# A change to a kernel

A Trainium2 kernel in raw Bass. Each change is traced through the code before it is run; then its result is given, and at the end why.

## The inputs

From the reference program:

~~~python
D_MODEL = 1024
BATCH = 1
SEQ = 256
DEPTH = 2
HEAD_DIM = 64
ROPE_DIM = HEAD_DIM // 4
ROPE_THETA = 500000.0
Q_BLOCK = 128
LN_EPS = 1e-5
DIFF_HEADS = 4
NSA_HEADS = 8
NSA_KV_HEADS = 2
NSA_CMP_LEN = 32
NSA_CMP_STRIDE = 16
NSA_CMP_HIDDEN = 256
NSA_SEL_LEN = 64
NSA_TOPK = 8
NSA_WINDOW = 512
NSA_Q_BLOCK = 64
NSA_N_BRANCH = 3
NSA_BIG = 1e4
NEG = -1e30
FOX_HEADS = D_MODEL // HEAD_DIM
FOX_WIDTH = FOX_HEADS * HEAD_DIM
D_FF = 4 * D_MODEL
ALPHA = (2 * DEPTH) ** 0.25
BETA = (8 * DEPTH) ** -0.25
N_EVEN = (DEPTH + 1) // 2
N_ODD = DEPTH // 2
DIFF_QK = DIFF_HEADS * 2 * HEAD_DIM
DIFF_V = DIFF_HEADS * 2 * HEAD_DIM
NSA_Q = NSA_HEADS * HEAD_DIM
NSA_KV = NSA_KV_HEADS * HEAD_DIM
EVEN_SPLITS = (DIFF_QK, DIFF_QK, DIFF_V, NSA_Q, NSA_KV, NSA_KV, NSA_KV, NSA_KV, NSA_KV, NSA_KV, NSA_HEADS * NSA_N_BRANCH)
EVEN_COLS = sum(EVEN_SPLITS)
EVEN_MIX = DIFF_V + NSA_Q
ODD_SPLITS = (FOX_WIDTH, FOX_WIDTH, FOX_WIDTH, FOX_HEADS)
ODD_COLS = sum(ODD_SPLITS)
DEPTH_2 = 1
def setup_inputs(seed=0):
    out = dict(first_inputs(seed))
    for name, value in second_inputs(seed + 1).items():
        if name != "x":
            out[name + "_2"] = value
    return out
def setup_inputs(seed=0):
    import zlib
    import numpy as np
    out = dict(_drawn_inputs(seed))
    spreads = {}
    factors = {'diff_subln': 3.785,
     'nsa_pe': 3.171,
     'nsa_cmp_b1': 5.353,
     'norm1_g_2': 2.817,
     'attn_sink_2': 64.0}
    for name, (base, spread) in spreads.items():
        noise = np.random.default_rng([zlib.crc32(name.encode()), seed]).standard_normal(out[name].shape)
        drawn = base * np.exp(spread * noise) if base else spread * noise
        out[name] = __import__('jax').numpy.asarray(drawn.astype(out[name].dtype))
    for name, factor in factors.items():
        out[name] = (out[name] * factor).astype(out[name].dtype)
    return out
~~~

## The kernel

This version passes the check below. Parts that the changes do not touch are left out, as marked.

~~~python
from contextlib import ExitStack
import math
import numpy as np
import concourse.bass as bass
from concourse import mybir
F32 = mybir.dt.float32
I32 = mybir.dt.int32
ALU = mybir.AluOpType
ACT = mybir.ActivationFunctionType
AX = mybir.AxisListType.X
P = 128
D = 1024
T = 256
TT = T // P
KT = D // P
HD = 64
SLOT = 2048
RING = 8
# ... lines 19 to 23 left out
NCMP = (T - 32) // 16 + 1
# ... lines 25 to 27 left out
SCALE = HD ** -0.5
# ... lines 29 to 38 left out
FIRST = {}
_n = 0
for _name, _count in SECTIONS:
    FIRST[_name] = _n
# ... lines 43 to 66 left out
        for row, n in KINDS[kind]:
# ... lines 68 to 154 left out
KEYS_AT = 5
KV_ROPE_AT = 7
ROPE_AT = (12, 16)
def group_units(g):
    return [u for u, unit in enumerate(UNITS) if unit[6] == g]
def build(nc, d_stream, d_params, d_consts, d_pool, d_x, d_ctx, d_gain, d_bias, d_ada, d_bada, d_final, d_out):
    with ExitStack() as ctx:
        def sb(name, shape, dt=F32):
            return ctx.enter_context(nc.sbuf_tensor(name, shape, dt))
        def sem(name):
            return ctx.enter_context(nc.semaphore(name))
# ... lines 166 to 171 left out
        xT = sb("xT", [P, KT, T])
# ... lines 173 to 177 left out
        vec = sb("vec_rows", [P, 4, D])
# ... lines 179 to 182 left out
        gate3 = sb("gate3", [P, TT, 24])
# ... lines 184 to 192 left out
        ps = ctx.enter_context(nc.psum_tensor("ps", [P, 8, 512], F32))
        s_full = [sem(f"slot_full{i}") for i in range(RING)]
        s_used = sem("chunks_used")
# ... lines 196 to 201 left out
        s_vecA = sem("vecA_loaded")
        s_vecB = sem("vecB_loaded")
# ... lines 204 to 219 left out
        s_projsb = sem("proj_sbuf")
# ... lines 221 to 236 left out
        s_cmpsb = sem("cmp_kv_sbuf")
        s_crot = sem("cmp_rotated")
# ... lines 239 to 256 left out
        s_odone = sem("outs_taken")
        s_coef = sem("group_factors_ready")
        s_ptaken = sem("groups_scaled")
        s_pmix = sem("group_rows_by_pool")
# ... lines 261 to 267 stand in the diff
        s_normed = sem("norms_done")
        s_relu = sem("mlp_relu")
        s_hT = sem("mlp_hidden")
        s_acc = sem("mlp_added")
# ... lines 272 to 319 left out
        def windows(tiles, g):
            row = tiles[:, g, :]
            return bass.AP(row.tensor, row.offset, [row.ap[0], (2, 16), (16, NCMP)])
        def C(name, p=P):
            a, w = CONST_AT[name]
            return con[0:p, a:a + w]
        def R(name, p=P):
            a, w = PARAM_AT[name]
            return par[0:p, a:a + w]
# ... lines 329 to 361 left out
        kcraw = qk[:, 28, 0:2 * NCMP]
# ... lines 363 to 366 left out
        kctmp = qk[:, 28, 64:64 + 2 * NCMP]
# ... lines 368 to 385 left out
                    qk[:, 16:24, :].rearrange("p a b -> p (a b)"), mix[:].rearrange("p t f -> p (t f)")]
        mod_slot = [w.rearrange("p (k n) -> p k n", k=4) for w in mod_slot]
        mod_sum = pairs[:].rearrange("p a b -> p (a b)")
        kvraw = qk[:, 18:20, :]
# ... lines 390 to 395 stand in the diff
        others = {VEC_SLOT: vec[:, 2:4, :].rearrange("p a f -> p (a f)"), CON_SLOT: con[:, tables:tables + SLOT],
                  Y_SLOT: y[:].rearrange("p t f -> p (t f)"), XT_SLOT: xT[:].rearrange("p k t -> p (k t)"),
                  PAR_SLOT: par[:, 0:SLOT]}
        moe_slot = lambda i: ring[:, i, :] if i < RING else others[i] if i in others else qslots[:, i - RING, :]
        def used(n):
            if BEFORE_LOOP <= n < BEFORE_LOOP + LOOPED:
                return s_late, n - BEFORE_LOOP + 1
            return s_used, RINGED + n + 1 - (LOOPED if n >= BEFORE_LOOP else 0)
# ... lines 404 to 408 left out
        hg_second = quad(vec[:, 0, :])
# ... lines 410 to 471 left out
        def _(sp):
            for t in range(TT):
                sp.dma_start(x[:, t, :], d_x[t * P:(t + 1) * P, :]).then_inc(s_x[t], 16)
            for s in range(RING):
                sp.dma_start(ring[:, s, :], d_stream[s]).then_inc(s_full[s], 16)
                if s == 3:
                    sp.dma_start(par[:], d_params).then_inc(s_const, 16)
            def load_rounds(first, end):
                with sp.Fori(first, end) as it:
                    for s in range(RING):
                        sp.wait_ge(s_used, it * RING + (s - RING + 1))
                        sp.dma_start(ring[:, s, :], d_stream[bass.ds(it * RING + s, 1)].rearrange("o p c -> (o p) c")
                                     ).then_inc(s_full[s], 16)
            def load_chunks(numbers):
                for n in numbers:
                    sp.wait_ge(s_used, n - RING + 1)
                    sp.dma_start(ring[:, n % RING, :], d_stream[streamed(n)]).then_inc(s_full[n % RING], 16)
            def swap_rows(out, rows, done):
                for head in (0, HD):
                    for at, other in ((0, 8), (8, 0)):
                        sp.dma_start(out[head + at:head + at + 8], rows[head + other:head + other + 8]).then_inc(done, 16)
            load_chunks(range(RING, 12))
# ... lines 494 to 500 stand in the diff
            sp.wait_ge(s_projsb, 5)
            swap_rows(kvtmp, kvraw.rearrange("p a b -> p (a b)"), s_swapkv)
            load_chunks(range(20, 21))
            sp.wait_ge(s_qhalf, 1)
            swap_rows(ropetmp[0], raw2[:, 0:2, :], s_swapq[0])
            load_chunks(range(21, 22))
            sp.wait_ge(s_projsb, 6)
            sp.wait_ge(s_kvroped, 2)
            swap_rows(ropetmp[1], raw2[:, 2:4, :], s_swapq[1])
            load_chunks(range(22, 3 * RING))
            load_rounds(3, PERMUTED.start // RING)
            load_chunks(PERMUTED)
            load_rounds(PERMUTED.stop // RING, RINGED // RING)
            load_chunks(range(RINGED // RING * RING, RINGED))
            def load(slot, index):
                sp.dma_start(moe_slot(slot), d_stream[bass.ds(index, 1)].rearrange("o p c -> (o p) c")
                             ).then_inc(m_full[slot], 16)
            def expert_ids(at, n):
                _, ids = nc.values_load_multi_w_load_instructions(schedi[:, at], engines=[sp.engine], min_val=0,
# ... lines 520 to 523 left out
            for n, (b, c, a) in enumerate(LOADS):
                slot = SLOT_OF[b, c, a][0]
                if n == 3 * FIXED:
                    sp.wait_ge(s_sched, 1)
# ... lines 528 to 532 left out
                if n >= MOE_SLOTS:
                    sp.wait_ge(*used(n - MOE_SLOTS))
                elif slot < RING:
                    sp.wait_ge(s_used, RINGED - RING + (slot - RINGED) % RING + 1)
                elif slot == VEC_SLOT:
                    sp.wait_ge(s_normed, 4)
                elif slot == Y_SLOT:
                    sp.wait_ge(s_turn, TURN_AT["rms2"] + 4)
                elif slot == XT_SLOT:
                    sp.wait_ge(s_used, FIRST["shared"] + 2)
                elif slot == PAR_SLOT:
                    sp.wait_ge(s_chosen, TT)
                else:
                    sp.wait_ge(s_odone, UNITS[-1][6] + 1)
                load(slot, RINGED + 3 * SCHEDULE[b][0][0][1] + c if n < 3 * FIXED else ids[a] * 3 + (RINGED + c))
            sp.wait_ge(s_unit, 4)
            more = sp.value_load(schedi[:, NEXP + UNITS_MAX:], min_val=1, max_val=MAX_MORE)
            with sp.Fori(0, more) as it:
                ids = expert_ids(bass.ds(it * PER_MORE + NEXP, PER_MORE), PER_MORE)
                for c in range(3):
                    for a in range(PER_MORE):
                        n = c * PER_MORE + a
                        sp.wait_ge(s_late, it * LOOPED + (n + 1))
                        load(LOOP_SLOTS[n][0], ids[a] * 3 + (RINGED + c))
            for t in range(TT):
                sp.wait_ge(s_outa, t + 1)
                sp.wait_ge(s_normed, 5 + t)
                sp.dma_start(d_out[t * P:(t + 1) * P, :], x[:, t, :]).then_inc(s_out, 16)
            sp.wait_ge(s_out, 16 * TT)
        @block.tensor
        def _(pe):
            def chunk(n, per=0, it=0):
                pe.wait_ge(s_full[n % RING], it * (16 * per) + 16 * (n // RING + 1) if per else 16 * (n // RING + 1))
                return ring[:, n % RING, :]
# ... lines 567 to 582 left out
            def panel(n0, started, jobs, k_per=4, between=None):
                width = SLOT // k_per
                for c in range(KT // k_per):
                    w = chunk(n0 + c).rearrange("p (k n) -> p k n", k=k_per)
                    for kind, src, col, n, bank, off in jobs:
                        for kk in range(k_per):
                            k = c * k_per + kk
                            if kind == "ws":
                                mm = pe.matmul(ps[0:n, bank, off:off + T], w[:, kk, col:col + n], src[:, k, :],
                                               start=bank not in started, stop=k == KT - 1, skip_group_check=True)
                                started.add(bank)
                            else:
                                t = kind
                                mm = pe.matmul(ps[:, bank, off:off + n], src[:, k, t * P:(t + 1) * P],
                                               w[:, kk, col:col + n], start=bank not in started, stop=k == KT - 1,
                                               skip_group_check=True)
                                started.add(bank)
                    mm.then_inc(s_used, 1)
                    if between and c == 0:
                        between()
            def rotate(rot, src, bank, n):
                return pe.matmul(ps[:, bank, 0:n], rot, src, start=True, stop=True)
            def attention(name, pieces=None):
# ... lines 606 to 613 stand in the diff
                        if i == TWO_BANKS:
                            pe.wait_ge(s_cmix, 2)
                        if UNITS[i][0] == "slc" and UNITS[i][2] == 4:
                            pe.wait_ge(s_ropeb, 1)
                        if UNITS[i][0] == "fox" and i == a + 8:
                            pe.wait_ge(s_projsb, 12)
# ... lines 620 to 622 left out
                        for k in range(len(pair[0][1])):
                            for n, (lhs, keys) in enumerate(pair):
# ... lines 625 to 641 left out
                    if a <= u < b:
# ... lines 643 to 647 left out
                        for t, val in enumerate(vals):
# ... lines 649 to 670 left out
            def out_projection(n0, name, tiles, before_last):
                ws = [chunk(n0 + c).rearrange("p (k n) -> p k n", k=2) for c in range(4)]
                for q in range(4):
# ... lines 674 to 678 left out
                    for k in range(KT):
# ... lines 680 to 683 left out
                        if q == 3 and k % 2 == 1:
                            mm.then_inc(s_used, 1)
                    if q < 3:
                        mm.then_inc(s_quarter, 1)
            def mlp(layer, name, hook=None, before_last=None):
                n0 = FIRST[f"mlp{layer}"]
                pe_done = layer * 2 * MLP_STEPS
                def by_token_halves(ws):
                    started = set()
                    for t in range(TT):
                        wait_columns(name, t)
                        for c in range(2):
# ... lines 696 to 704 left out
                            if t == 1:
                                mm.then_inc(s_used, 1)
                def step(it, last, first=False):
                    for j in range(2):
# ... lines 709 to 713 left out
                        for c in range(2):
                            w = chunk(n0 + 2 * j + c, 1, it).rearrange("p (k n) -> p k n", k=4)
                            for m in range(4):
                                bank = 4 + 2 * j + m // 2
                                for kk in range(4):
                                    k = 4 * c + kk
                                    mm = pe.matmul(ps[:, bank, (m % 2) * T:(m % 2 + 1) * T], w[:, kk, m * P:(m + 1) * P],
                                                   xT[:, k, :], start=bank not in started, stop=k == KT - 1,
                                                   skip_group_check=True)
                                    started.add(bank)
                            mm.then_inc(s_used, 1)
                    pe.wait_ge(s_acc, it + (layer * MLP_STEPS + EARLY))
                    ws = []
                    for q in range(4):
# ... lines 728 to 730 left out
                        for k in range(8):
# ... lines 732 to 737 left out
                            if q == 3 and k % 2 == 1:
                                mm.then_inc(s_used, 1)
# ... lines 740 to 752 left out
            def rotate4(rot, s, dst=6):
                for m in range(2):
                    mm = rotate(rot, raw[:, s, 2 * m:2 * m + 2, :], dst + m, 512)
                mm.then_inc(s_rot, 1)
            panel(FIRST["kv_cmp"], set(), [("ws", xT, 0, P, 0, 0), ("ws", xT, P, P, 0, T), ("ws", xT, 2 * P, P, 1, 0),
                                           (0, xT, 3 * P, P, 1, T), (1, xT, 3 * P, P, 1, T + P)])
            panel(FIRST["qk_diff"], set(), ws4(2))
            pe.wait_ge(s_const, 32)
            pe.wait_ge(s_projsb, 1)
            panel(FIRST["qk_diff"] + 2, set(), ws4(0))
            n0 = FIRST["cmp"]
            pe.wait_ge(s_blk, 4)
            for c in range(2):
                ws = [chunk(n0 + 2 * c + j).rearrange("p (m n) -> p m n", m=8) for j in range(2)]
                for mi in range(8):
                    m = 8 * c + mi
                    for j in range(2):
                        mm = pe.matmul(ps[j * HD:j * HD + 2 * NCMP, 4, 0:256], cmpin[:, j, m, :, :].rearrange("p g n -> p (g n)"),
                                       ws[j][:, mi, :], start=m == 0, stop=m == 15, skip_group_check=True)
                        if mi == 7:
                            mm.then_inc(s_used, 1)
            def turn_hidden():
                pe.wait_ge(s_hrow, 1)
                for j in range(2):
                    rows = slice(j * HD, j * HD + 2 * NCMP)
                    for nt in range(2):
                        mm = pe.transpose(ps[:, 4 + j, nt * 32:nt * 32 + 2 * NCMP],
                                          hrow[rows, nt * P:(nt + 1) * P], ident[rows, rows])
                mm.then_inc(s_hps, 1)
            pe.wait_ge(s_projsb, 3)
            for c in range(2):
                w = chunk(FIRST["v_diff"] + c).rearrange("p (k n) -> p k n", k=4)
                for t in range(TT):
# ... lines 786 to 793 stand in the diff
                    turn_hidden()
            def compressed():
                pe.wait_ge(s_hidsb, 1)
                for nt in range(2):
                    pe.matmul(ps[:, 7, 0:2 * NCMP], R("w2k")[:, nt * P:(nt + 1) * P], hidT[:, nt, :],
                                   start=nt == 0, stop=nt == 1)
                for nt in range(2):
                    mm = pe.matmul(ps[0:8 * NCMP, 7, 64:64 + HD], hidV[:, nt, :], R("w2v")[:, nt * HD:(nt + 1) * HD],
                                   start=nt == 0, stop=nt == 1)
                mm.then_inc(s_cmp, 1)
            def compressed_scores():
                pe.wait_ge(s_projsb, 6)
# ... lines 806 to 815 left out
                for qt in range(TT):
                    mm = pe.transpose(ps[0:8 * NCMP, 7, qt * P:(qt + 1) * P], cprob[:, qt * 8 * NCMP:(qt + 1) * 8 * NCMP], ident)
                mm.then_inc(s_cpT, 1)
            def compressed_sums(qt):
# ... lines 820 to 845 stand in the diff
                    k = 4 * c + kk
                    mm = pe.matmul(ps[:, 7 - half, mm2 * T:(mm2 + 1) * T], w[:, kk, m * P:(m + 1) * P], xT[:, k, :],
                                   start=k == 0 and mm2 == 0, stop=k == KT - 1, skip_group_check=True)
                if half == 0 and c == 1 and mm2 == 1:
                    mm.then_inc(s_qps, 1)
                if half == 1 and mm2 == 1:
                    mm.then_inc(s_used, 1)
            pe.wait_ge(s_roped, 2)
            attention("a0", {
                0: [compressed, lambda: window_keys(0)], 1: [lambda: window_keys(4)], 2: [lambda: window_values(0),
                                                                                         lambda: pe.wait_ge(s_projsb, 4)],
# ... lines 857 to 861 left out
            out_projection(FIRST["out_even"], "mix0", KT, lambda: turn_rows(x, "ln0", 0))
            mlp(0, "ln0", before_last=lambda: turn_rows(x, "ln1", 0))
            n0 = FIRST["in_odd"]
            ws = [chunk(n0 + c).rearrange("p (k n) -> p k n", k=4) for c in range(2)]
            for t in range(TT):
                wait_columns("ln1", t)
                for k in range(KT):
                    if t == 0 and k == 6:
                        turn_rows(x, "ln1", 1)
                    rows = xT[:, k, t * P:(t + 1) * P]
                    pe.matmul(ps[:, 4, 16 * t:16 * (t + 1)], rows, R("wforget")[:, k * 16:(k + 1) * 16],
                              start=k == 0 and t == 0, stop=k == KT - 1, skip_group_check=True)
                    mm = pe.matmul(ps[:, t, :], rows, ws[k // 4][:, k % 4, :], start=k == 0, stop=k == KT - 1)
                    if t == 1 and k % 4 == 3:
                        mm.then_inc(s_used, 1)
# ... lines 877 to 881 left out
            for j in range(2, 5):
                if j >= 3:
                    pe.wait_ge(s_projsb, 6 + IN_ODD_BANKS.index(IN_ODD_BANKS[j], 0, j) + 1)
# ... lines 885 to 894 left out
            pe.wait_ge(s_projsb, 8)
# ... lines 896 to 898 left out
            pe.wait_ge(s_projsb, 11)
            pe.wait_ge(s_msb, 1)
            pe.wait_ge(s_caug, 32)
            attention("a1", {
                0: [lambda: last_keys(2, 0, 4)], 1: [lambda: last_keys(3, 0, 4, T).then_inc(s_used, 1)],
                2: [lambda: last_keys(2, 1, 4)], 3: [lambda: last_keys(3, 1, 4, T).then_inc(s_used, 1)]})
# ... lines 905 to 925 left out
            def keys_values(t):
# ... lines 927 to 929 left out
                for k in range(KT):
                    mm = pe.matmul(ps[:, 3, cols], xT[:, k, cols], w[:, k, P:2 * P], start=False, stop=k == KT - 1,
                                   skip_group_check=True)
# ... lines 933 to 938 left out
            keys_values(1).then_inc(s_used, 1)
            n0 = FIRST["in_2"] + 1
            panel(n0, set(), ws4(0))
            pe.wait_ge(s_projsb, 13)
            rotate(C("rot2"), raw[:, 1, 0, :], 2, T).then_inc(s_rot, 1)
            mod_columns(1, 16, 3)
            def rotate_last():
                pe.wait_ge(s_projsb, 14)
                rotate4(C("rot2"), 0)
            panel(n0 + 2, set(), [(t, xT, 0, 512, 4 + t, 0) for t in range(TT)], between=rotate_last)
            def pool_products():
                pe.wait_ge(s_projsb, 15)
# ... lines 951 to 980 left out
            def shared_up(c, t):
# ... lines 982 to 990 left out
                if t == 1:
                    mm.then_inc(s_used, 1)
# ... lines 993 to 1059 left out
            shared_down(0, 1).then_inc(s_used, 1)
# ... lines 1061 to 1099 left out
            def down(experts, slots, buf, counts):
# ... lines 1101 to 1106 left out
                for k in range(2):
                    for half in range(2):
                        for a, tiles in enumerate(experts):
                            for lo, width in tiles:
                                mm = pe.matmul(ps[lo:lo + width, 5 + half, :],
                                               probT[:, buf, k * P + lo:k * P + lo + width],
                                               ws[a][:, k, half * 512:(half + 1) * 512], start=k == 0, stop=k == 1,
                                               skip_group_check=True)
# ... lines 1115 to 1187 left out
        def _(act):
            chain = [0]
            def link(ins):
                chain[0] += 1
                ins.then_inc(s_act, 1)
                act.wait_ge(s_act, chain[0])
            def panel_done(section, n):
                act.wait_ge(s_used, FIRST[section] + n)
# ... lines 1196 to 1207 left out
            def copy(dst, src, **kw):
                return act.activation(dst, src, ACT.Copy, **kw)
# ... lines 1210 to 1213 left out
            def exps(name, hooks=None):
                a, b = INSTANCES[name]
                for u in range(a, b + 6):
                    if u < b:
                        nk = UNITS[u][3]
                        act.wait_ge(s_mask, u + 1)
                        if u >= 4:
                            act.wait_ge(s_pT, u - 3)
                        act.activation(prob[:, u % 4, 0:nk], masked[:, u % 4, 0:nk], ACT.Exp, bias=negmax[:, u:u + 1],
                                       scale=-1.0, accum_out=esum[:, u:u + 1]).then_inc(s_exp, 1)
                    if a <= u - 5 < b and group_units(UNITS[u - 5][6])[-1] == u - 5:
                        kind, qt, _, _, _, _, g = UNITS[u - 5]
                        if g < POOLED:
                            act.wait_ge(s_o, g + 1)
                            if g >= 2:
                                act.wait_ge(s_ptaken, g - 1)
                            n = UNITS[u - 5][5] * len(group_units(g))
                            copy(evacuated(g)[:, 0:n], ps[:, 4 + g % 2, 0:n]).then_inc(s_odone, 1)
                        if kind == "loc":
                            act.wait_ge(s_sinkin, qt + 1)
                            act.activation(esink, sinksh, ACT.Exp).then_inc(s_esink, 1)
                    if hooks and u - a in hooks:
                        hooks[u - a]()
# ... lines 1237 to 1260 left out
            act.activation(csil[:].rearrange("p k c -> p (k c)"), R("cvec"), ACT.Silu).then_inc(s_csil, 1)
            act.wait_ge(s_lam, 1)
            act.activation(lexp, lsum, ACT.Exp).then_inc(s_lexp, 1)
            panel_done("kv_cmp", 2)
            for j in range(2):
                for g in range(2):
                    rows = slice(g * HD, (g + 1) * HD)
                    copy(XS(j)[0:HD, g, :], ps[rows, 0, j * T:(j + 1) * T])
                    i = copy(XS(j)[HD:P, g, 0:T - 1], ps[rows, 0, j * T + 1:(j + 1) * T])
            copy(kvraw[:, 0, :], ps[:, 1, 0:T])
            for t in range(TT):
                i = copy(v[:, t, 512:640], ps[:, 1, T + t * P:T + (t + 1) * P])
            i.then_inc(s_projsb, 1)
            panel_done("qk_diff", 2)
            copy_panel(raw[:, 0], 2).then_inc(s_projsb, 1)
            panel_done("qk_diff", 4)
            copy_panel(raw[:, 1], 0).then_inc(s_projsb, 1)
            panel_done("cmp", 4)
            for j in range(2):
                i = copy(hrow[j * HD:j * HD + 2 * NCMP, :], ps[j * HD:j * HD + 2 * NCMP, 4, 0:256])
            i.then_inc(s_hrow, 1)
            act.wait_ge(s_hps, 1)
            for nt in range(2):
                act.activation(hidT[:, nt, :], ps[:, 4, nt * 32:nt * 32 + 2 * NCMP],
                               ACT.Gelu_apprx_tanh, bias=R("b1")[:, nt:nt + 1])
                one = ps[:, 5, nt * 32:nt * 32 + 2 * NCMP].rearrange("p (g n) -> p g n", g=2)
                i = act.activation(hidV[:, nt, :].rearrange("p (g h n) -> p g h n", g=2, h=4),
                                   one.unsqueeze(2).to_broadcast([P, 2, 4, NCMP]),
# ... lines 1289 to 1300 stand in the diff
                copy(kcraw, ps[:, 7, 0:2 * NCMP]).then_inc(s_cmpsb, 1)
            def take_window():
# ... lines 1303 to 1310 stand in the diff
                else:
                    panel_done("q_nsa", 2)
                copy(raw2[:, 2 * half:2 * half + 2, :], ps[:, 7 - half, :].rearrange("p (a c) -> p a c", a=2)
                     ).then_inc(s_projsb if half else s_qhalf, 1)
            def spread_keys(j, g):
                act.wait_ge(s_kvroped, 2)
                for o in range(2):
                    i = copy(qk[o * HD:(o + 1) * HD, 12 + 2 * j + g, :], qk[g * HD:(g + 1) * HD, 16 + j, :])
                if j == 1 and g == 1:
                    i.then_inc(s_roped, 1)
            def exp_compressed():
                act.wait_ge(s_csub, 1)
                act.activation(cprob, cprob, ACT.Exp, scale=SCALE).then_inc(s_cexp, 1)
            def take_compressed_turn():
                act.wait_ge(s_cpT, 1)
                copy(cprobT, ps[0:8 * NCMP, 7, 0:T]).then_inc(s_cpTsb, 1)
            def take_compressed_sums(qt):
                act.wait_ge(s_cout, qt + 1)
                copy(mix[:, qt, 512:1024], ps[:, 6 + qt, :]).then_inc(s_cmix, 1)
# ... lines 1330 to 1336 stand in the diff
                | turn_first_half("a0"))
            warm()
            take_turn("mix0", xT, only=1)
            stds_and_turns("ln0")
            def mlp(layer):
                with act.Fori(0, MLP_STEPS) as it:
                    for j in range(2):
                        base = layer * 2 * MLP_STEPS
                        act.wait_ge(s_used, it * 8 + (FIRST[f"mlp{layer}"] + 2 * j + 2))
# ... lines 1346 to 1351 left out
            def spread_heads(dst, h, bank, off, scale=1.0):
                for o in range(2):
                    i = copy(dst[0:HD, h + o, :], ps[o * HD:(o + 1) * HD, bank, off:off + T], scale=scale)
                return i
            for j in range(5):
                panel_done("in_odd", 2 * j + 2)
                b = IN_ODD_BANKS[j]
                if j == 0:
                    copy(flogit, ps[:, 4, 0:TT * 16]).then_inc(s_frow, 1)
# ... lines 1361 to 1364 left out
                else:
                    for t in range(TT):
                        i = copy(v[:, t, 512 * j:512 * (j + 1)], ps[:, b + t, :])
                i.then_inc(s_projsb, 1)
                if j == 2:
                    act.wait_ge(s_fdve, 1)
                    link(act.activation(mix[0:16, 0, 256:512], mix[0:16, 0, 256:512], ACT.Exp, scale=-1.0))
# ... lines 1372 to 1374 left out
            def take_last_keys():
# ... lines 1376 to 1378 left out
                i.then_inc(s_projsb, 1)
# ... lines 1380 to 1393 left out
            for i in range(2):
                act.wait_ge(s_mps, 2 + i)
                copy(gaterow[:, 1 - i, :], ps[:, 6 - 2 * i:8 - 2 * i, :].rearrange("p a b -> p (a b)")).then_inc(s_msb, 1)
# ... lines 1397 to 1406 left out
            i.then_inc(s_projsb, 1)
            panel_done("in_2", 3)
            copy_panel(raw[:, 0], 0).then_inc(s_projsb, 1)
            act.wait_ge(s_mps, 4)
            copy(modT[:, 16:32, 0], ps[:, 3, 0:16]).then_inc(s_msb, 1)
# ... lines 1412 to 1414 left out
            i.then_inc(s_projsb, 1)
# ... lines 1416 to 1431 left out
            def take_h2(t):
                for half in range(2):
                    act.wait_ge(s_h2, 2 * t + half + 1)
                    copy(h2[:, t, half * 512:(half + 1) * 512], ps[:, 2 * t + half, :]).then_inc(s_h2sb, 1)
# ... lines 1436 to 1447 left out
            copy(weightT, ps[E, 0, 0:256]).then_inc(s_wT, 1)
            def take_gathered(pair, part):
                act.wait_ge(s_gather, 2 * pair + part + 1)
                to = hg_second if part else hg_first[pair % 2]
                copy(to[:, 0:2, :].rearrange("p k c -> p (k c)"), ps[:, 5, :]).then_inc(s_hga, 1)
            def take_units(n):
                act.wait_ge(s_gather, n)
                copy(hg[:, 0:4, :].rearrange("p k c -> p (k c)"), ps[:, 4, :]).then_inc(s_hga, 1)
# ... lines 1456 to 1479 left out
            def first_half_out(t):
                act.activation(x[:, t, 0:512], y[:, t, 0:512], ACT.Copy, scale=rstd[:, t:t + 1]).then_inc(s_outa, 1)
# ... lines 1482 to 1489 left out
        def _(dve):
            chain = [0]
            def link(ins):
                chain[0] += 1
                ins.then_inc(s_dve, 1)
                dve.wait_ge(s_dve, chain[0])
# ... lines 1496 to 1537 left out
            def take_group(g):
# ... lines 1539 to 1551 left out
                if kind == "loc":
                    dve.tensor_tensor(sinksh, R("sink"), negmax[:, a:a + n], ALU.add).then_inc(s_sinkin, 1)
# ... lines 1554 to 1586 left out
            def branch_gates():
                dve.wait_ge(s_expgate, 1)
# ... lines 1589 to 1603 left out
            def compressed_less_max():
                dve.tensor_tensor(by_key, by_key, cmax.unsqueeze(2).to_broadcast(per_key), ALU.subtract).then_inc(s_csub, 1)
# ... lines 1606 to 1609 left out
            def compressed_weighed():
                link(dve.tensor_tensor(csums, csums, cgate, ALU.mult))
                dve.tensor_tensor(by_key, by_key, csums.unsqueeze(2).to_broadcast(per_key), ALU.mult).then_inc(s_cprob, 1)
            def attention(name, hooks):
                a, b = INSTANCES[name]
                for i in range(a, b + 6):
                    if i < b:
                        kind, qt, h, nk, _, _, _ = UNITS[i]
                        _, _, mask, _ = unit_operands(i)
                        dve.wait_ge(s_sc, i + 1)
                        if i >= 4:
                            dve.wait_ge(s_exp, i - 3)
                        first = negsink[:, h:h + 1] if kind == "loc" else 1e38
                        dve.tensor_tensor_reduce(out=masked[:, i % 4, 0:nk], in0=scores(i)[:, 0:nk], in1=mask,
                                                 scale=-1.0 if kind == "fox" else -SCALE, scalar=first,
                                                 op0=ALU.add, op1=ALU.min, accum_out=negmax[:, i:i + 1]).then_inc(s_mask, 1)
                    u = i - 3
                    if a <= u < b:
                        nk = UNITS[u][3]
                        n = P if nk >= P else nk
                        w = P * ((nk + P - 1) // P)
                        dve.wait_ge(s_pT, u + 1)
                        dve.tensor_copy(probT[0:n, u % 2, 0:w], ps[0:n, 2 + u % 2, 0:w]).then_inc(s_pTsb, 1)
                    u = i - 5
                    if a <= u < b and u == group_units(UNITS[u][6])[-1]:
                        take_group(UNITS[u][6])
                    if i - a in hooks:
                        hooks[i - a]()
# ... lines 1638 to 1643 left out
            rows = [0]
            def layer_norm(t, g_row, b_row, s_vec, v_vec, turned=True):
# ... lines 1646 to 1655 left out
                if turned:
                    rows[0] += 1
                    i.then_inc(s_rows, 1)
                    dve.wait_ge(s_rows, rows[0])
# ... lines 1660 to 1662 left out
            def inverse_rms(t, sums):
# ... lines 1664 to 1666 left out
                dve.tensor_scalar(var2[:, c], ss[:, c], 1.0 / D, RMS_EPS, ALU.mult, ALU.add).then_inc(s_var, 1)
# ... lines 1668 to 1684 left out
            def residual(section, before, norm, name):
                for q in range(4):
# ... lines 1687 to 1689 left out
                    else:
                        dve.wait_ge(s_used, FIRST[section] + 4)
# ... lines 1692 to 1713 left out
            def mlp(layer, norm, hook=None, name=None):
# ... lines 1715 to 1718 left out
                def step(it, last):
# ... lines 1720 to 1726 left out
                    for q in range(4):
                        if q < 3:
                            dve.wait_ge(s_quarter, it * 3 + (3 * layer * (MLP_STEPS + 1) + 3 + q + 1))
                        else:
                            dve.wait_ge(s_used, it * 8 + (FIRST[f"mlp{layer}"] + 8))
# ... lines 1732 to 1751 left out
            rows[0] = 2
            for t in range(TT):
                dve.wait_ge(s_x[t], 16)
                dve.engine_nop().then_inc(s_rows, 1)
# ... lines 1756 to 1761 stand in the diff
            link(dve.tensor_scalar(csums[:, 0:8], own, 0.5, None, ALU.is_gt))
            link(dve.scalar_tensor_tensor(out=own, in0=own, scalar=NCMP + 0.5, in1=csums[:, 0:8], op0=ALU.is_lt, op1=ALU.mult))
            dve.tensor_reduce(fold[:], ident.rearrange("p (a r) -> p r a", a=4), AX, ALU.add).then_inc(s_fold, 1)
            lam4 = R("lam").rearrange("p (a d) -> p a d", a=4)
# ... lines 1766 to 1772 left out
            link(dve.tensor_scalar(negsink[:], R("sink"), -1.0, None, ALU.mult))
# ... lines 1774 to 1777 left out
            dve.tensor_scalar(thresholds, C("iota1")[:, 0:UNIT_ROUNDS], float(UNIT), -float(UNIT), ALU.mult, ALU.add)
            dve.memset(kept[:], 3e30)
            dve.tensor_scalar(ecol, C("place1"), -1.0, None, ALU.add)
            dve.tensor_scalar(keymul, C("place1"), float(FIXED), float(NEXP), ALU.is_gt, ALU.mult)
            link(dve.tensor_scalar(keyadd, C("place1"), float(FIXED), 1e6, ALU.is_le, ALU.mult))
            link(dve.scalar_tensor_tensor(out=keyadd, in0=keyadd, scalar=float(NEXP), in1=C("place1"), op0=ALU.add,
                                          op1=ALU.subtract))
            link(dve.tensor_reduce(turn_sign, C("rot1"), AX, ALU.add))
            link(dve.tensor_scalar(C("sin1"), C("sin1"), turn_sign, -1.0, ALU.mult, ALU.mult))
            for half in range(2):
                dve.wait_ge(s_projsb, 2 + half)
                dve.wait_ge(s_swap[half], 64)
                rope_swapped(qk[:, 4 * half:4 * half + 4, :], raw[:, half], swapped[:, half], C("cos1"), C("sin1")
                             ).then_inc(s_roped, 1)
# ... lines 1792 to 1798 stand in the diff
                    i = dve.tensor_tensor(kblock[rows, :, o, :], a, b, ALU.add)
                i.then_inc(s_ckey, 1)
            def rope_kv():
                dve.wait_ge(s_projsb, 5)
                dve.wait_ge(s_swapkv, 64)
                two = [P, 2, T]
                cos, sin = (C(n).unsqueeze(1).to_broadcast(two) for n in ("cos1", "sin1"))
# ... lines 1806 to 1810 left out
            def rotated_queries(half):
                dve.wait_ge(s_swapq[half], 64)
                sin = C("sin1").unsqueeze(1).to_broadcast([P, 2, T])
                dve.tensor_tensor(ropetmp[half], ropetmp[half], sin, ALU.mult).then_inc(s_part, 1)
# ... lines 1815 to 1821 stand in the diff
            take_turn("mix0", xT, only=1)
            residual("out_even", 0, lambda t: layer_norm(t, vec[:, 0, :], vec[:, 2, :], s_vecA, 32), "ln0")
            normed()
            take_turn("ln0", xT, only=1)
            mlp(0, lambda t: layer_norm(t, vec[:, 1, :], vec[:, 3, :], s_vecB, 32), name="ln1")
# ... lines 1827 to 1831 left out
            fb = R("fbias", 16)
# ... lines 1833 to 1849 left out
            for c in range(2):
                i = dve.scalar_tensor_tensor(out=amod[:, 8 * c:8 * c + 8], in0=modT[:, 8:16, c], scalar=1.0, in1=R("norm1"),
# ... lines 1852 to 1863 left out
            dve.tensor_scalar(var2, var_c, 1.0 / D, RMS_EPS, ALU.mult, ALU.add).then_inc(s_var, 1)
# ... lines 1865 to 1885 left out
            rope(qk[:, 0:4, :], raw[:, 0], 6, C("cos2"), C("sin2"), 4).then_inc(s_roped, 1)
# ... lines 1887 to 1891 left out
            for q in range(4):
# ... lines 1893 to 1895 left out
                else:
                    dve.wait_ge(s_used, FIRST["out_2"] + 4)
# ... lines 1898 to 2035 left out
            dve.tensor_scalar(perm, C("expert", NEXP), place, None, ALU.is_equal).then_inc(s_perm, 1)
# ... lines 2037 to 2087 left out
            dve.tensor_tensor(guarded, quarter_ms[:, :, 0], guard.to_broadcast([P, TT]), ALU.add)
            add_quarter(3)
            dve.wait_ge(s_xfin, 4)
            dve.wait_ge(s_vecB, 80)
            link(dve.tensor_tensor(y[:, 1, 512:1024], x[:, 1, 512:1024], vec[:, 1, 512:1024], ALU.mult))
# ... lines 2093 to 2102 left out
        def _(pool):
            def row(dst, src, s):
                pool.dma_start(dst, src.to_broadcast([P, D])).then_inc(s, 16)
# ... lines 2106 to 2108 left out
            pool.wait_ge(s_projsb, 1)
            pe3 = R("pe").rearrange("p (j m) -> p j m", j=2)
            for j in range(2):
                for g in range(2):
                    pool.tensor_copy(cmpin[:, j, :, g, :], windows(XS(j), g)).then_inc(s_pool, 1)
# ... lines 2114 to 2122 stand in the diff
                for at, i, n in rows:
                    pool.dma_start(mod_sum[0:1, at * D:(at + n) * D], d_bada[0:1, i * D:(i + n) * D]).then_inc(s_bada, 16)
            def load_modulation(c, n):
                pool.dma_start(mod_slot[c], d_ada[bass.ds(n, 1)].rearrange("o p (k n) -> (o p) k n", k=4)
# ... lines 2127 to 2134 left out
            def link(ins):
                steps[0] += 1
                ins.then_inc(s_pool, 1)
                pool.wait_ge(s_pool, steps[0])
            def cosine_part(half):
                if half == 0:
                    pool.wait_ge(s_qhalf, 1)
                else:
                    pool.wait_ge(s_projsb, 6)
                link(pool.tensor_tensor(qk[:, 8 + 2 * half:10 + 2 * half, :], raw2[:, 2 * half:2 * half + 2, :],
                                        C("cos1").unsqueeze(1).to_broadcast([P, 2, T]), ALU.mult))
# ... lines 2146 to 2185 left out
            def norm_first_kind(t):
                dif = mix[:, t, 0:512].rearrange("p (h w) -> p h w", h=4)
                link(pool.tensor_tensor(dif, dif, drs[:, 4 * t:4 * t + 4].unsqueeze(2).to_broadcast([P, 4, P]), ALU.mult))
                link(pool.tensor_tensor(dif, dif, R("subln").unsqueeze(1).to_broadcast([P, 4, P]), ALU.mult))
            def spread_values():
                pool.wait_ge(s_ckey, 1)
                pool.wait_ge(s_kvroped, 2)
                pool.tensor_tensor(vblock.rearrange("p (h d) -> p h d", h=8),
                                   vcmp[0:8 * NCMP, :].unsqueeze(1).to_broadcast([8 * NCMP, 8, HD]),
                                   own[0:8 * NCMP, :].unsqueeze(2).to_broadcast([8 * NCMP, 8, HD]), ALU.mult
# ... lines 2196 to 2198 left out
            spread_values()
            roped_queries(0)
            cosine_part(1)
            scale_group(1)
# ... lines 2203 to 2208 stand in the diff
            norm_first_kind(1)
            for g in range(5, POOLED):
                scale_group(g)
            pool.wait_ge(s_odone, UNITS[INSTANCES["a0"][1] - 1][6] + 1)
# ... lines 2213 to 2216 left out
            row(vec[:, 0, :], d_gain[1, 0:1, :], s_vecA)
            row(vec[:, 2, :], d_bias[1, 0:1, :], s_vecA)
            load_modulation_later(0)
            pool.wait_ge(s_normed, 2)
            row(vec[:, 1, :], d_gain[1, 1:2, :], s_vecB)
            row(vec[:, 3, :], d_bias[1, 1:2, :], s_vecB)
# ... lines 2223 to 2235 left out
            row(vec[:, 1, :], d_final[0:1, :], s_vecB)
            pool.wait_ge(s_turn, TURN_AT["rms1"] + 4)
            pool.dma_start(poolmat, d_pool).then_inc(s_poolmat, 16)
            last = FIRST["shared"] + 2
            pool.wait_ge(s_msb, 2)
            pool.wait_ge(s_full[last % RING], 16 * (last // RING + 1))
# ... lines 2242 to 2246 left out
            pool.wait_ge(s_vecA, 64)
            pool.wait_ge(s_vecB, 80)
            for q in range(3):
                t, cols = q // 2, slice((q % 2) * 512, (q % 2 + 1) * 512)
                pool.wait_ge(s_xfin, q + 1)
                pool.tensor_tensor(y[:, t, cols], x[:, t, cols], vec[:, 1, cols], ALU.mult).then_inc(s_gained, 1)
# ... lines 2253 to 2268 left out
def shape_constants():
# ... lines 2270 to 2276 left out
    row, col = np.arange(T) // 64, np.arange(T) % 64
# ... lines 2278 to 2283 left out
    rows = lambda a: np.moveaxis(a, 0, 1).reshape(P, -1)
    parts = {
# ... lines 2286 to 2288 left out
        "rowvalid": rows(valid.any(2)[:, :, None].astype(f)), "iota8": np.tile(np.arange(8), (P, 1)),
# ... lines 2290 to 2378 left out
~~~

## The check

Each version is built for the chip and then run in the instruction-level simulator with its race detector on. The run must end, and the outputs must be finite and agree with the reference within bounds. A version can fail by a data race, a semaphore race, a deadlock, NaN or inf, wrong values, a read of memory that it has not written, or a refusal by the build. The simulator fills memory that was never written with NaN and refuses most reads of bytes that still belong to an earlier tile.

## Change 1, to the kernel above

~~~diff
--- before.py
+++ after.py
@@ -261,7 +261,7 @@
         s_dms = sem("first_kind_squares")
         s_drs = sem("first_kind_inverse_roots")
         s_expgate = sem("gate_exponentials")
-        s_gates = sem("gates_sbuf")
+        s_gatew = sem("gate_weights_placed")
         s_restaken = sem("residual_taken")
         s_var = sem("variance_ready")
         s_std = sem("std_ready")
@@ -390,6 +390,7 @@
         raw2 = qk[:, 20:24, :]
         swapped = prob.rearrange("p a b -> p (a b)").rearrange("p (s t c) -> p s t c", s=2, t=4)
         kvtmp = gaterow[:, 1, 0:512]
+        window_w = vec[:].rearrange("p a f -> p (a f)")[:, 0:KT * (2 * P + 24)].rearrange("p (k c) -> p k c", k=KT)
         ropetmp = [gaterow[:, 1, 512 * (1 - m):512 * (2 - m)].rearrange("p (a c) -> p a c", a=2) for m in range(2)]
         qslots = qk[:].rearrange("p a b -> p (a b)").rearrange("p (s c) -> p s c", c=SLOT)
         tables = CONST_AT["rot1"][0]
@@ -494,7 +495,9 @@
             sp.wait_ge(s_zeroed, 2)
             sp.wait_ge(s_projsb, 2)
             swap_rows(swapped[:, 0], raw[:, 0], s_swap[0])
-            load_chunks(range(12, 13))
+            n = FIRST["kv_win"]
+            sp.wait_ge(s_used, n - RING + 1)
+            sp.dma_start(window_w[:, :, 0:2 * P], d_stream[n].rearrange("p (k c) -> p k c", k=KT)).then_inc(s_full[n % RING], 16)
             sp.wait_ge(s_projsb, 3)
             swap_rows(swapped[:, 1], raw[:, 1], s_swap[1])
             load_chunks(range(13, 20))
@@ -606,8 +609,6 @@
                 a, b = INSTANCES[name]
                 for i in range(a, b + 4):
                     if i < b and i % 2 == 0:
-                        if i == 0:
-                            pe.wait_ge(s_gates, 1)
                         if UNITS[i][0] == "slc" and UNITS[i - 1][0] == "diff":
                             pe.wait_ge(s_roped, 4)
                             pe.wait_ge(s_ckey, 2)
@@ -786,8 +787,6 @@
                     for kk in range(4):
                         k = 4 * c + kk
                         rows = xT[:, k, t * P:(t + 1) * P]
-                        pe.matmul(ps[:, 1, t * 24:(t + 1) * 24], rows, R("wgate")[:, k * 24:(k + 1) * 24],
-                                  start=k == 0 and t == 0, stop=k == KT - 1, skip_group_check=True)
                         mm = pe.matmul(ps[:, 2 + t, :], rows, w[:, kk, :], start=k == 0, stop=k == KT - 1)
                 mm.then_inc(s_used, 1)
                 if c == 0:
@@ -820,26 +819,33 @@
                 pe.wait_ge(s_cpTsb, 1)
                 pe.wait_ge(s_vspread, 1)
                 pe.matmul(ps[:, 6 + qt, :], cprobT[:, qt * P:(qt + 1) * P], vblock, start=True, stop=True).then_inc(s_cout, 1)
+            def window_weights():
+                n = FIRST["kv_win"]
+                pe.wait_ge(s_full[n % RING], 16 * (n // RING + 1))
+                return window_w
             def window_keys(k0):
-                w = chunk(FIRST["kv_win"]).rearrange("p (k n) -> p k n", k=8)
+                w = window_weights()
                 for k in range(k0, k0 + 4):
                     pe.matmul(ps[:, 6, 0:T], w[:, k, 0:P], xT[:, k, :], start=k == 0, stop=k == KT - 1, skip_group_check=True)
             def window_values(t):
-                w = chunk(FIRST["kv_win"]).rearrange("p (k n) -> p k n", k=8)
+                w = window_weights()
+                if t == 0:
+                    pe.wait_ge(s_gatew, 1)
+                else:
+                    pe.wait_ge(s_cmpsb, 1)
                 for k in range(KT):
-                    mm = pe.matmul(ps[:, 6, T + t * P:T + (t + 1) * P], xT[:, k, t * P:(t + 1) * P], w[:, k, P:2 * P],
-                                   start=False, stop=k == KT - 1, skip_group_check=True)
+                    mm = pe.matmul(ps[:, 6 + t, T:T + P + 24], xT[:, k, t * P:(t + 1) * P], w[:, k, P:2 * P + 24],
+                                   start=t == 1 and k == 0, stop=k == KT - 1, skip_group_check=True)
                 if t == TT - 1:
                     mm.then_inc(s_used, 1)
             def rotate_compressed():
                 pe.wait_ge(s_cmpsb, 1)
-                rotate(C("rot1"), kcraw, 7, 2 * NCMP).then_inc(s_crot, 1)
+                rotate(C("rot1"), kcraw, 5, 2 * NCMP).then_inc(s_crot, 1)
             def queries(half, c, mm2):
                 if c == 0 and mm2 == 0:
+                    pe.wait_ge(s_projsb, 5)
                     if half == 0:
                         pe.wait_ge(s_ckey, 2)
-                    else:
-                        pe.wait_ge(s_projsb, 5)
                 w = chunk(FIRST["q_nsa"] + c).rearrange("p (k n) -> p k n", k=4)
                 m = 2 * half + mm2
                 for kk in range(4):
@@ -1289,12 +1295,9 @@
                                    ACT.Gelu_apprx_tanh, bias=R("b1")[:, 2 + nt:3 + nt])
             i.then_inc(s_hidsb, 1)
             panel_done("v_diff", 2)
-            copy(gate3[:], ps[:, 1, 0:48].rearrange("p (t c) -> p t c", t=2)).then_inc(s_gates, 1)
             for t in range(TT):
                 i = copy(v[:, t, 0:512], ps[:, 2 + t, :])
             i.then_inc(s_projsb, 1)
-            act.wait_ge(s_gates, 1)
-            act.activation(gate3[:], gate3[:], ACT.Exp, scale=-1.0).then_inc(s_expgate, 1)
             def take_compressed():
                 act.wait_ge(s_cmp, 1)
                 copy(vcmp[0:8 * NCMP, :], ps[0:8 * NCMP, 7, 64:64 + HD]).then_inc(s_ckey, 1)
@@ -1303,8 +1306,13 @@
                 panel_done("kv_win", 1)
                 copy(kvraw[:, 1, :], ps[:, 6, 0:T])
                 for t in range(TT):
-                    i = copy(v[:, t, 640:768], ps[:, 6, T + t * P:T + (t + 1) * P])
+                    copy(v[:, t, 640:768], ps[:, 6 + t, T:T + P])
+                for t in range(TT):
+                    i = copy(gate3[:, t, :], ps[:, 6 + t, T + P:T + P + 24])
                 i.then_inc(s_projsb, 1)
+            def exp_gates():
+                act.wait_ge(s_projsb, 5)
+                act.activation(gate3[:], gate3[:], ACT.Exp, scale=-1.0).then_inc(s_expgate, 1)
             def take_queries(half):
                 if half == 0:
                     act.wait_ge(s_qps, 1)
@@ -1330,7 +1338,7 @@
             def turn_first_half(name, tiles=KT):
                 a, b = INSTANCES[name]
                 return {b - a + 1: lambda: take_turn(name.replace("a", "mix"), xT, tiles, 0)}
-            exps("a0", {2: take_compressed, 4: take_window, 10: lambda: take_queries(0), 13: lambda: take_queries(1),
+            exps("a0", {2: take_compressed, 4: take_window, 5: exp_gates, 10: lambda: take_queries(0), 13: lambda: take_queries(1),
                         CMP_AT + 4: exp_compressed, CMP_AT + 9: take_compressed_turn,
                         CMP_AT + 11: lambda: take_compressed_sums(0), CMP_AT + 12: lambda: take_compressed_sums(1)} | {
                 (9, 11, 12, 14)[2 * j + g]: (lambda j=j, g=g: spread_keys(j, g)) for j in range(2) for g in range(2)}
@@ -1756,6 +1764,7 @@
             take_turn("x0", xT)
             dve.wait_ge(s_const, 32)
             dve.wait_ge(s_ident, 16)
+            dve.tensor_copy(window_w[:, :, 2 * P:2 * P + 24], R("wgate").rearrange("p (k c) -> p k c", k=KT)).then_inc(s_gatew, 1)
             dve.memset(kblock[:], 0.0)
             dve.memset(threehalves, 1.5)
             link(dve.tensor_scalar(own, C("iota8"), -float(NCMP), C("place1"), ALU.mult, ALU.add))
@@ -1792,7 +1801,7 @@
             def rope_compressed():
                 dve.wait_ge(s_crot, 1)
                 dve.tensor_tensor(kcd, kcraw, C("cosc"), ALU.mult)
-                link(dve.tensor_tensor(kctmp, ps[:, 7, 0:2 * NCMP], C("sinc"), ALU.mult))
+                link(dve.tensor_tensor(kctmp, ps[:, 5, 0:2 * NCMP], C("sinc"), ALU.mult))
                 for o in range(2):
                     rows = slice(o * HD, (o + 1) * HD)
                     a, b = (w[rows, :].rearrange("p (g n) -> p g n", g=2) for w in (kcd, kctmp))
@@ -1815,7 +1824,7 @@
             def turn_first_half(name):
                 a, b = INSTANCES[name]
                 return {b - a + 1: lambda: take_turn(name.replace("a", "mix"), xT, only=0)}
-            attention("a0", {2: branch_gates, KEYS_AT: rope_compressed, KV_ROPE_AT: rope_kv, ROPE_AT[0]: lambda: rotated_queries(0),
+            attention("a0", {8: branch_gates, KEYS_AT: rope_compressed, KV_ROPE_AT: rope_kv, ROPE_AT[0]: lambda: rotated_queries(0),
                              ROPE_AT[1]: lambda: rotated_queries(1), CMP_AT + 1: compressed_masked, CMP_AT + 2: compressed_max,
                              CMP_AT + 3: compressed_less_max, CMP_AT + 5: compressed_factors,
                              CMP_AT + 6: compressed_weighed} | norm_diff() | turn_first_half("a0"))
@@ -2114,9 +2123,6 @@
                     pool.wait_ge(s_pool, 2 * j + g + 1)
                     pool.tensor_tensor(cmpin[:, j, :, g, :], cmpin[:, j, :, g, :],
                                        pe3[:, j, :].unsqueeze(2).to_broadcast([P, 16, NCMP]), ALU.add).then_inc(s_blk, 1)
-            for i in range(2):
-                row(vec[:, i, :], d_gain[0, i:i + 1, :], s_vecB if i else s_vecA)
-                row(vec[:, 2 + i, :], d_bias[0, i:i + 1, :], s_vecB if i else s_vecA)
             def start_sums(layer, rows):
                 pool.memset(mod_sum, 0.0).then_inc(s_zero, 1)
                 pool.wait_ge(s_zero, layer + 1)
@@ -2203,6 +2209,10 @@
             roped_queries(1)
             scale_group(2)
             scale_group(3)
+            pool.wait_ge(s_projsb, 6)
+            for i, done in enumerate((s_vecA, s_vecB)):
+                row(vec[:, i, :], d_gain[0, i:i + 1, :], done)
+                row(vec[:, 2 + i, :], d_bias[0, i:i + 1, :], done)
             newton()
             norm_first_kind(0)
             scale_group(4)
~~~

### Trace

**Step 1. The diff in order.**
- Semaphore `s_gates` goes and `s_gatew` comes.
- `window_w` is a view of `vec`: 8 blocks of 280 floats, 2240 of 4096.
- SP loads chunk `kv_win` into columns 0:256 of each block, still on `s_full[n % RING]`.
- PE attention loses the `s_gates` wait at `i == 0`.
- The gate matmuls in bank 1 go.
- `window_values(t)` writes bank 6+t, columns 256:408. `rotate_compressed` moves to bank 5. Both halves of `queries` wait `s_projsb` 5.
- ACT: gate copies move into `take_window`; `exp_gates` becomes hook 5.
- DVE copies `wgate` into `window_w`, reads rotated keys from bank 5, and runs `branch_gates` at 8 instead of 2.
- Pool loads the gains after `s_projsb` 6, before `newton()`.

**Step 2. Chunk number and counts.** Sections before `kv_win` consume 2 + 4 + 4 + 2 = 12 chunks, so n = 12 and n % 8 = 4. SP waits `s_used` ≥ 5. PE waits `s_full[4]` ≥ 16·(1+1) = 32; chunk 4 gave 16 and this DMA gives 16. Chunk 20 reuses the semaphore only after `s_used` ≥ 13, which `window_values(1)` raises after PE has passed its waits for 32. Two increments never mix. Ring slot 4 simply stays idle meanwhile.

**Step 3. Shapes and legality.** The source is [P,8,256] of 2048 columns; the destination is [P,8,256] with step 280. The DVE copy is [P,8,24] from 192 columns of `wgate`. Bytes are disjoint: k·280+0..255 against k·280+256..279. The DMA steps partitions in dim 0 only. The moving operand `w[:, k, P:2 * P + 24]` is 152 contiguous floats. The output columns 256:408 stay inside a 512-column bank.

**Step 4. Who writes the 24 gate columns before PE reads them?** DVE copies after `dve.wait_ge(s_const, 32)`, the parameter and constant loads. PE waits `s_gatew` 1 in `window_values(0)`; `window_keys` reads only columns 0:128, written by the awaited DMA. `window_values(1)` follows on the same queue. Covered.

**Step 5. Can the gains overwrite `window_w` too early?** The old loads stood before `start_sums`; the new ones follow `pool.wait_ge(s_projsb, 6)`. The count runs: 1 kv_cmp, 2 and 3 qk_diff, 4 v_diff, 5 `take_window`, 6 `take_queries(1)`. Value 5 needs `panel_done("kv_win", 1)`, that is the completed last matmul of `window_values(1)`. So PE's reads, and the writes by DVE and SP that they awaited, lie before the gains. `layer_norm` still waits for 32 on `s_vecA` and `s_vecB`, two DMAs each. Pool had already waited for 6 in `cosine_part(1)`, so no new block arises.

**Step 6. Does anything else hold `vec` early?** From the old gain loads onward `vec` was occupied by gains, so no other live data sat there. Before them, the aliasing of `XS` and other scratch is in left-out lines and cannot be checked. The printed lines put nothing else there.

**Step 7. The removed wait at `i == 0`.** It kept the first scores off bank 1 while ACT read gates there. The remaining reader of banks 0 and 1 is the second qk_diff copy, increment 3, and PE waits `s_projsb` 3 before v_diff. Banks 2 and 3 have their own wait, `s_projsb` 4, in piece 2; `s_gates` fired before those copies and never covered them.

**Step 8. Bank 6 and accumulate bits.** `window_keys(0)` has `start` at k = 0, which clears the bits of the whole bank over all four quadrants, as the Trainium skill's PSUM page states. Columns 256:408 are then clear, and the first matmul with `start=False` overwrites, later ones add. One product gives values and gates together. For t = 1, `start` at k = 0 clears bank 7.

**Step 9. Bank 7.** `compressed()` left keys in 0:30 and values in 64:128. ACT copies values first, then keys with `s_cmpsb`; ACT is a strict FIFO. `window_values(1)` waits `s_cmpsb` 1. The next writer, `queries(0)`, uses bank 7 and now waits `s_projsb` 5, raised by the last gate copy out of that bank. The half-1 queries in bank 6 have the same wait.

**Step 10. Bank 5: can group 1 collide with the rotated keys?** Before: bank 5 held the turned hidden rows, read by ACT up to `s_hidsb`, which `compressed()` awaits. After: group g uses bank 4 + g%2. A group of width-128 units fills 512 columns with 4, and Pool's `norm_first_kind(0)` after `scale_group(3)`, `norm_first_kind(1)` after group 4, agree with four diff groups of four. So group 1 starts at unit 4. DVE evacuates unit 4's transpose at i = 7, while `rope_compressed` runs at i = 5 and its `link` waits for the bank-5 read. PE's value product for unit 4 needs that probT copy; the wait itself is in left-out lines, but probT cannot be used otherwise. Even groups starting at unit 3 would be ordered; a start at unit 2 would not, yet the counts above exclude it.

**Step 11. Deadlock?** `window_values(1)` waits for ACT hook 2, which needs `s_mask` 3, hence `s_sc` 3, from the score pair issued at i = 2. Its piece number is left out; `window_values(0)` is in piece 2, so it cannot precede that. ACT hook 4 needs `s_mask` 5, `s_pT` 1 and `s_used` 13. `queries(0)` already needed `s_ckey` 2, from DVE i = 5, later than mask 5; adding `s_projsb` 5 adds only ACT's hook 4. DVE hook 5 needs `s_crot`, whose source needs only `s_cmpsb`. SP's chunks 13 to 19 wait at most for `s_used` 12. No cycle appears.

**Step 12. Gates.** `exp_gates` waits `s_projsb` 5, which covers the same-engine read after write. DVE `branch_gates` at i = 8 waits `s_expgate`, raised at ACT u = 5, needing `s_mask` 6 and `s_pT` 2, both available. Could group 0, taken at i = 3 + 5 = 8 before the hook, need gates? It is a diff group; the first gated groups come after unit 15. Compressed factors follow the roped queries at 16. Could key 8 be overwritten by the `|` merges? `norm_diff` needs group 1, taken at 12, so its keys are larger. ACT key 5 is free beside 9 to 14.

**Step 13. Weighing.** No fault follows from the printed lines. The riskiest new access is the rotated keys in bank 5, closed by `KEYS_AT` = 5 preceding DVE's probT copy for unit 4; next is the reuse of `vec`, closed by `pool.wait_ge(s_projsb, 6)`. What remains open is early scratch in `vec` and the left-out piece table. The forecast is a pass.

Verdict before the run: it passes the check (chance of passing: 84 in 100).

### Result

The version passed the check. It also gave the right result on a Trainium2 chip.

## Why change 1 passed

A near version failed with a semaphore race:

~~~text
SemaphoreRace: SP (I-77) increments semaphore 104:slot_full4 from 16 to 32 and is not ordered after PE (I-2720)'s wait for it >= 16, which can be met by SP (I-59) (incremented it to 16) and also by this update: on hardware the wait may pass after either.
~~~

From that version to this one:

~~~diff
--- before.py
+++ after.py
@@ -497,4 +497,5 @@
             swap_rows(swapped[:, 0], raw[:, 0], s_swap[0])
             n = FIRST["kv_win"]
+            sp.wait_ge(s_used, n - RING + 1)
             sp.dma_start(window_w[:, :, 0:2 * P], d_stream[n].rearrange("p (k c) -> p k c", k=KT)).then_inc(s_full[n % RING], 16)
             sp.wait_ge(s_projsb, 3)
@@ -510,7 +511,4 @@
             sp.wait_ge(s_kvroped, 2)
             swap_rows(ropetmp[1], raw2[:, 2:4, :], s_swapq[1])
-            for i, done in enumerate((s_vecA, s_vecB)):
-                sp.dma_start(vec[:, i, :], d_gain[0, i:i + 1, :].to_broadcast([P, D])).then_inc(done, 16)
-                sp.dma_start(vec[:, 2 + i, :], d_bias[0, i:i + 1, :].to_broadcast([P, D])).then_inc(done, 16)
             load_chunks(range(22, 3 * RING))
             load_rounds(3, PERMUTED.start // RING)
@@ -2212,4 +2210,8 @@
             scale_group(2)
             scale_group(3)
+            pool.wait_ge(s_projsb, 6)
+            for i, done in enumerate((s_vecA, s_vecB)):
+                row(vec[:, i, :], d_gain[0, i:i + 1, :], done)
+                row(vec[:, 2 + i, :], d_bias[0, i:i + 1, :], done)
             newton()
             norm_first_kind(0)
~~~

The easiest place to break was the second load on `s_full[4]`. `kv_win` is chunk 12 (2 + 4 + 4 + 2 chunks precede it), and 12 % 8 = 4, so its DMA raises the same semaphore as chunk 4. Its data goes to `window_w`, not to ring slot 4. That may suggest that the slot's reuse wait is needless, but the semaphore is still reused.

`sp.wait_ge(s_used, n - RING + 1)` holds SP until `s_used` is 5, so PE has finished chunk 4 and passed its wait for 16. The near version lacks that line. Its `sp.wait_ge(s_projsb, 2)` reaches back only through `panel_done("qk_diff", 2)`, which is `s_used` 4 and covers chunks 0 to 3. The message says just this: SP's update from 16 to 32 is not ordered after PE's wait for at least 16.

The rule comes from the message. The Trainium skill's DMA page gives the chip's side: two DMAs in flight on one semaphore can fill each other's count before the first has landed.

Reuse of `vec` by the gains is closed by `pool.wait_ge(s_projsb, 6)`, since count 5 already needs `s_used` 13. The near version's other difference, gains loaded from SP, is not named by the message; its effect alone is not run.

The trace in hindsight. Step 2 decided it: it computed n = 12, `s_full[4]`, the wait for `s_used` 5 and PE's wait for 32. It did not say that `s_projsb` 2 stops at `s_used` 4, which is why the line is indispensable.

Step 10 rested on group sizes inferred from Pool's call order, and step 12 on the same sizes and on the unprinted value of `CMP_AT`. Step 11 lacked the printed table of later pieces, and step 6 could not see where `XS` lies. The pass settles these doubts for the simulator's check: no deadlock, no race on bank 5 or on `vec`, and right values. The separate chip run shows a right result there.

To carry over. When a load is redirected away from a ring slot but keeps that slot's DMA semaphore, check that the issuing engine still waits until the consumer has passed its wait on the earlier load, or at least until that load has completed, even though the bytes no longer overlap.
